# A change to a kernel

A Trainium2 kernel in raw Bass for eight cores. Each change is traced through the code before it is run; then its result is given, and at the end why.

## The inputs

From the reference program:

~~~python
D_MODEL = 1024
BATCH = 8
SEQ = 2048
DEPTH = 4
DEC_BATCH = 128
DEC_SEQ = 1
PAST_LEN = 16384
PAGE_SIZE = 128
CONV_WIDTH = D_MODEL // 2
CONV_HEADS = 8
CONV_K = 3
SSM_WIDTH = D_MODEL // 2
SSM_GROUP = 16
SSM_GROUPS = SSM_WIDTH // SSM_GROUP
SSM_STATE = 64
_FF_RAW = (8 * D_MODEL + 2) // 3
D_FF = ((_FF_RAW + 255) // 256) * 256
N_IN = 3 * CONV_WIDTH + SSM_WIDTH + 2 * D_MODEL
RMS_EPS = 1e-6
DT_MIN = 1e-3
DT_MAX = 1e-1
kernel_name = "gated_conv_s5_hybrid_step"
def setup_inputs(seed: int = 0) -> dict:
    key = jax.random.key(seed)
    ks = jax.random.split(key, 32)
    f32 = jnp.float32
    nrm = lambda k, s, sc: jax.random.normal(k, s, f32) * sc
    lam_im_base = jnp.pi * jnp.arange(SSM_STATE, dtype=f32)
    return {
        "x_prompt": nrm(ks[0], (BATCH, SEQ, D_MODEL), 1.0),
        "x_sample": nrm(ks[1], (DEC_BATCH, DEC_SEQ, D_MODEL), 1.0),
        "state_conv": nrm(ks[2], (DEPTH, DEC_BATCH, CONV_K - 1, CONV_WIDTH), 1.0),
        "state_ssm_re": nrm(ks[3], (DEPTH, DEC_BATCH, SSM_GROUPS, SSM_STATE), 0.5),
        "state_ssm_im": nrm(ks[4], (DEPTH, DEC_BATCH, SSM_GROUPS, SSM_STATE), 0.5),
        "norm1_g": 1.0 + nrm(ks[5], (DEPTH, D_MODEL), 0.02),
        "w_in": nrm(ks[6], (DEPTH, D_MODEL, N_IN), D_MODEL ** -0.5),
        "conv_w": nrm(ks[7], (DEPTH, CONV_K, CONV_WIDTH), CONV_K ** -0.5),
        "conv_b": nrm(ks[8], (DEPTH, CONV_WIDTH), 0.01),
        "ssm_lam_re": -0.5 + nrm(ks[9], (DEPTH, SSM_GROUPS, SSM_STATE), 0.01),
        "ssm_lam_im": lam_im_base + nrm(ks[10], (DEPTH, SSM_GROUPS, SSM_STATE), 0.01),
        "ssm_log_dt": jax.random.uniform(ks[11], (DEPTH, SSM_GROUPS), f32,
                                         math.log(DT_MIN), math.log(DT_MAX)),
        "ssm_b_re": nrm(ks[12], (DEPTH, SSM_GROUPS, SSM_STATE, SSM_GROUP), (2 * SSM_GROUP) ** -0.5),
        "ssm_b_im": nrm(ks[13], (DEPTH, SSM_GROUPS, SSM_STATE, SSM_GROUP), (2 * SSM_GROUP) ** -0.5),
        "ssm_c_re": nrm(ks[14], (DEPTH, SSM_GROUPS, SSM_GROUP, SSM_STATE), SSM_STATE ** -0.5),
        "ssm_c_im": nrm(ks[15], (DEPTH, SSM_GROUPS, SSM_GROUP, SSM_STATE), SSM_STATE ** -0.5),
        "ssm_d": nrm(ks[16], (DEPTH, SSM_WIDTH), 1.0),
        "w_glu": nrm(ks[17], (DEPTH, SSM_WIDTH, SSM_WIDTH), SSM_WIDTH ** -0.5),
        "b_glu": nrm(ks[18], (DEPTH, SSM_WIDTH), 0.01),
        "w_branch": nrm(ks[19], (DEPTH, CONV_WIDTH + SSM_WIDTH, D_MODEL), (D_MODEL // 2) ** -0.5),
        "w_out": nrm(ks[20], (DEPTH, D_MODEL, D_MODEL), (2 * DEPTH * D_MODEL) ** -0.5),
        "norm2_g": 1.0 + nrm(ks[21], (DEPTH, D_MODEL), 0.02),
        "w_gate_up": nrm(ks[22], (DEPTH, D_MODEL, 2 * D_FF), D_MODEL ** -0.5),
        "w_down": nrm(ks[23], (DEPTH, D_FF, D_MODEL), (2 * DEPTH * D_FF) ** -0.5),
        "final_g": 1.0 + nrm(ks[24], (D_MODEL,), 0.02),
    }
~~~

## The kernel

This version passes the check below. Parts that the changes do not touch are left out, as marked.

~~~python
import math
from contextlib import ExitStack
import numpy as np
import concourse.bass as bass
import concourse.mybir as mybir
from concourse.bass_utils import run_bass_kernel_spmd
F32 = mybir.dt.float32
BF16 = mybir.dt.bfloat16
ALU = mybir.AluOpType
AF = mybir.ActivationFunctionType
D = 1024
DEPTH = 4
NS = 16
# ... lines 14 to 62 left out
KINDS = ("proj", "ssm", "sum", "kfp", "par",
         "ut", "vcp", "acc", "ys", "gate", "sig", "silu", "sq", "rstd", "wbf", "bxb", "caf", "kfa", "sstb", "pex",
         "v", "cin", "tap", "ya", "h", "x", "utg", "m", "g", "hbf", "scan", "tw", "cm", "kfd", "fgx", "snew", "pv",
         "msk", "vs", "dd", "snc", "yb", "ysc")
# ... lines 67 to 76 left out
    def wait_ge(self, kind, *key):
        if self.counting:
            return
        v = self.counts.at[(kind,) + key]
        if self.seen.get(kind, 0) < v:
            self.seen[kind] = v
            self.eng.wait_ge(self.counts.sems[kind], v)
# ... lines 84 to 86 left out
    def wait_ge(self, sem, v):
        return self
# ... lines 89 to 112 left out
def build():
    nc = bass.Bass("TRN2", target_bir_lowering=False, dynamic_dma_scratch_size=4096)
    def din(name, shape):
        return nc.dram_tensor(name, list(shape), F32, kind="ExternalInput").ap()
    def dout(name, shape):
        return nc.dram_tensor(name, list(shape), F32, kind="ExternalOutput").ap()
    xp = din("xp", [2, 128, 8, 1024])
    xs = din("xs", [128, 8, NS])
    sst_in = din("sst", [DEPTH, 128, 2, 16, NS])
    scv_in = din("scv", [DEPTH, 128, 2, 4, NS])
    wseq = din("wseq", [DEPTH, 128, WLEN])
    pt_in = din("pt", [128, NPT])
    lam_in = din("lam", [128, 3, 64])
    bst_in = din("bst", [DEPTH, 128, 2, 256])
    bch_in = din("bch", [DEPTH, 4, 32, 512])
    c_in = din("cst", [DEPTH, 128, 2, 256])
    yp = dout("yp", [2, 128, 8, 1024])
    ysm = dout("ysm", [128, 8, NS])
    pconv_o = dout("pconv", [128, DEPTH, 2, 4])
    hc_o = dout("hc", [128, DEPTH, 2, 16])
    sconv_o = dout("sconv_o", [DEPTH, 128, 2, 4, NS])
    ssn_o = dout("ssn_o", [DEPTH, 128, 2, 16, NS])
    chd = nc.dram_tensor("chd", [5, DEPTH, 4, 2, 2, 4, 64], F32, kind="Internal").ap()
    kept = {"w": (8192, BF16), "c": (9216, BF16), "k": (4096, BF16), "t": (4096, F32)}
    kept = {z: nc.dram_tensor("kept_" + z, [DEPTH, 128, n], dt, kind="Internal").ap() for z, (n, dt) in kept.items()}
    es = ExitStack()
    def sb(name, shape, dt=F32):
        return es.enter_context(nc.sbuf_tensor(name, list(shape), dt))
    X = sb("X", [128, 8, NCOL])
    H = sb("H", [128, 8, NCOL], BF16)
    R = sb("R", [128, 16, NCOL], BF16)
    RING = sb("RING", [128, NSLOT, 2048], BF16)
    SCR = sb("SCR", [128, NSCR, 520])
    CIN0 = sb("CIN", [128, 256 + NCOL])
    TW = sb("TW", [128, 2, 16, 128])
    GS = sb("GS", [128, 2, 4, 128])
    HB2 = sb("HBF", [128, 2, 1032], BF16)
    HBF = HB2[:].rearrange("p h (r q k) -> p h r q k", r=2, q=4)
    V = sb("V", [128, 16, 2, 128], BF16)
    VS = sb("VS", [128, 16, NS], BF16)
    WBF = sb("WBF", [128, 2, 2, 16, 128], BF16)
    CAF = sb("CAF", [128, 2, 16, 9, 32], BF16)
    KF = sb("KF", [128, 16, 256], BF16)
    BXB = sb("BXB", [128, 2, 16, 32], BF16)
    PRS = sb("PRS", [128, 5, 512])
    AB = sb("AB", [128, 7, 64])
    HC = sb("HC", [128, DEPTH, 2, 16])
    CONVST = sb("CONVST", [128, DEPTH, 2, 4])
    PT = sb("PT", [128, NPT])
    IDF = sb("IDF", [128, 128])
    ID32 = sb("ID32", [128, 32])
    ONESB = sb("ONESB", [128, 128], BF16)
    MG2 = sb("MG2", [128, 2])
    EPSC = sb("EPSC", [128, 3])
    SST = sb("SST", [128, 2, 16, NS])
    SSTB = sb("SSTB", [128, 2, 16, NS], BF16)
    SNEW = sb("SNEW", [128, 2, 16, NS])
    SCV = sb("SCV", [128, 2, 4, NS])
    CINS = sb("CINS", [128, 4, NS])
    PS = es.enter_context(nc.psum_tensor("ps", [128, 8, 512], F32))
    CH = R[:, 0:2, :].rearrange("p a b -> p (a b)").bitcast(F32)[:, 0:640].rearrange("p (z c) -> p z c", z=10)
    TP = WBF[0:64].rearrange("p a b q c -> p (a b q c)").bitcast(F32)[:, 0:1280].rearrange("p (z c) -> p z c", z=10)
    CIN1 = R[:, 12:16, :].rearrange("p a b -> p (a b)").bitcast(F32)[:, 0:256 + NCOL]
    CINB = (CIN0[:], CIN1)
    CINF = R[:, 12:16, :].rearrange("p a b -> p (a b)").bitcast(F32)[:, 0:2048]
    VF = V[:].rearrange("p q h k -> p (q h k)").bitcast(F32).rearrange("p (f x) -> p f x", f=4)
    HF = [HB2[:, hb, :].bitcast(F32)[:, 0:512] for hb in range(2)]
    PW = (CIN0[:, 0:512], CIN0[:, 512:1024], CINF[:, 0:512], CINF[:, 512:1024])
    PA = (HF[0], HF[1], CINF[:, 1024:1536], CINF[:, 1536:2048])
    def rf32(a, b, n):
        return R[:, a:b, :].rearrange("p a b -> p (a b)").bitcast(F32)[:, 0:n]
    def table_inputs(it):
# ... lines 185 to 191 stand in the diff
                 + [f"{k}{z}" for k in ("keep", "back") for z in "wckt"]
                 + [f"{k}{f}" for k in ("pbt", "pw", "pa4") for f in range(4)])
    sems = {k: es.enter_context(nc.semaphore(f"s_{k}")) for k in KINDS}
    sems.update({k: es.enter_context(nc.semaphore(f"d_{k}")) for k in dma_kinds})
    counts = Counts(sems)
    mark = counts.mark
    state = {"counting": True}
    BANK = {}
    SLOT = {}
    UNIT_END = {}
    def bc(ap, dims, off=0):
        return bass.AP(ap.tensor, ap.offset + off, [list(ap.ap[0])] + [list(x) for x in dims])
    def pcol(name, idx):
        r = PTB[name] + idx
        return PT[:, r:r + 1]
    def half_of(it):
        return it // DEPTH, it % DEPTH
    def blocks(it):
        return BLOCKS[it // DEPTH]
    def has_s(it):
        return it // DEPTH == SAMPLE_HALF
    def x_loaded(W, half, b, c0, n, kt):
        W.wait_ge(f"lx{b}{kt // 4}", half)
        if c0 + n > 1024:
            W.wait_ge("lxs", half)
    WBG = WBF[:].rearrange("p a b q c -> p (a b q c)").bitcast(F32)
    def gate_at(it, j, b, n):
        if it // DEPTH == 0:
            i = (2 * j + b) % 8
            if i < 4:
                return [("wbg", 2 * i + g, WBG[:, 1024 * i + 512 * g:1024 * i + 512 * g + n]) for g in range(2)]
            i -= 4
        else:
            i = (3 * j + b) % 9
            if i < 5:
                return [("wbg", 2 * i + g, WBG[:, 768 * i + 384 * g:768 * i + 384 * g + n]) for g in range(2)]
            i -= 5
        return [("scr", 2 * i + g, SCR[:, 2 * i + g, 0:n]) for g in range(2)]
    def kf_bank(it, r):
        return 7 if it else 4 + r % 4
    def wide(i, c0, n):
        return bc(SCR[:, i, 0:1], [[1, n]], c0)
    TWF = TW[:].rearrange("p r q k -> p (r q k)")
    def sig_at(it, b, mo, n):
        k = 4 * b + mo if it // DEPTH == 0 else (4 * b + mo) % 10
        w = 512 if it // DEPTH == 0 else 384
        return k, TWF[:, w * k:w * k + n]
    def x_before(it, which, kt, b):
        if which == "n2":
            return ("x", it, "wo", kt, b)
        if which == "n1" and it % DEPTH == 0:
            return None
        return ("x", it - 1 if which == "n1" else it, "fd1", kt, b)
    TAILJ = (4, 5, 6, 7)
    def tensor(e):
        W = Waits(e, counts, state["counting"])
        rel = {}
        st = {"u": 0, "banks": list(range(8)), "i": 0}
        def take(b):
            if b in rel:
                W.wait_ge(*rel[b])
            return b
        def ring():
            st["i"] = (st["i"] + 1) % len(st["banks"])
            return take(st["banks"][st["i"]])
        def unit(tag):
            i = st["u"]
            ui = i % NU
            assert UNITS[ui][0] == tag, (tag, UNITS[ui])
            st["u"] = i + 1
            slot = i % NSLOT
            W.wait_ge(f"w{slot}", i)
# ... lines 264 to 297 left out
        def kf_taps(it, r):
            bk = take(kf_bank(it, r))
            W.wait_ge("caf", it, 7, 1)
# ... lines 301 to 309 left out
            rel[bk] = ("kfd", it, r)
        H8 = [(k, k) for k in range(8)]
        def state_in(it, f):
            for bk in (0, 1):
                take(bk)
            if it < DEPTH:
                for hs in range(2):
                    W.wait_ge("wbf", it, 3, hs, 1)
# ... lines 318 to 330 left out
        def state_out(it, f):
# ... lines 332 to 334 left out
            if it < DEPTH:
                W.wait_ge("kfd", it, 7)
# ... lines 337 to 344 left out
            if it < DEPTH:
                W.wait_ge("caf", it, 8, 1)
# ... lines 347 to 558 left out
        def parameters():
            for z in range(10):
# ... lines 561 to 563 left out
                W.wait_ge("pv", "z")
                ins = e.matmul(PS[0:64, bk, 128 * (z % 4):128 * (z % 4) + 128], lhsT=CH[:, z, :], rhs=IDF[:], start=True, stop=True)
                rel[bk] = ("pv", "tp")
            ins.then_inc(*mark("par"))
        W.wait_ge("msk", "aff")
# ... lines 569 to 573 left out
        for it in range(NIT):
# ... lines 575 to 588 left out
    def scalar(e):
        W = Waits(e, counts, state["counting"])
# ... lines 591 to 599 left out
        def norm(it, which, n_id, b, c0, n):
            W.wait_ge("msk", "id")
# ... lines 602 to 623 left out
        def inputs(it):
            if it:
                W.wait_ge("keepw", it - 1)
            for f in range(4):
                for hs in (1, 0):
                    for g2 in range(2):
                        yield ("cm", it, "w", f, hs)
                        W.wait_ge("cm", it, "w", f, hs)
                        src = table_inputs(it)[0 if hs else 1][f]
                        act(WBF[:, hs, :, 4 * f:4 * f + 4, 64 * g2:64 * g2 + 64], src.rearrange("p (z q x) -> p z q x", z=2, q=4), AF.Copy,
                            scale=MG2[:, g2:g2 + 1]).then_inc(*mark("wbf", it, f, hs, g2))
        def outputs_begin(it):
            if it:
                W.wait_ge("keepc", it - 1)
            for g2 in range(2):
                h = slice(64 * g2, 64 * g2 + 64)
                yield ("cm", it, "bx")
                W.wait_ge("cm", it, "bx")
                act(BXB[h, :, :, 16 * g2:16 * g2 + 16], PQ[1][h], AF.Copy).then_inc(*mark("bxb", it, g2))
            yield from outputs(it, 0, 0)
        def outputs(it, m0, m1):
            for m in range(m0, m1 + 1):
                src = STC if m == 0 else PQ[1 + m % 2]
                for g2 in range(2):
                    h = slice(64 * g2, 64 * g2 + 64)
                    yield ("cm", it, "c", m)
                    W.wait_ge("cm", it, "c", m)
                    act(CAF[h, :, :, m, 16 * g2:16 * g2 + 16], src[h], AF.Copy).then_inc(*mark("caf", it, m, g2))
        def tables(it):
            yield from inputs(it)
            yield from outputs_begin(it)
            yield from outputs(it, 1, 8)
        def run(g):
            for _ in g:
                pass
        def kf_taps(it, r):
            if it:
                W.wait_ge("keepk", it - 1)
            W.wait_ge("kfp", it, r)
            act(KF[:, 2 * r:2 * r + 2, 128:256], PS[:, kf_bank(it, r), :].rearrange("p (q c) -> p q c", q=2)[:, :, 128:256], AF.Copy).then_inc(*mark("kfa", it, r, 3))
            for s4 in range(3):
                h = slice(32 * s4, 32 * s4 + 32)
                act(KF[h, 2 * r:2 * r + 2, 32 * s4 + 32:128], PS[h, kf_bank(it, r), :].rearrange("p (q c) -> p q c", q=2)[:, :, 32 * s4 + 32:128],
                    AF.Copy).then_inc(*mark("kfa", it, r, s4))
        def mixer(it):
            half, l = half_of(it)
            blks = blocks(it)
            nb = len(blks)
            if has_s(it):
                W.wait_ge("sst", l)
                act(SSTB[:], SST[:], AF.Copy).then_inc(*mark("sstb", it))
            def v_copy(f, b, c0, n):
                if b == 0:
                    slot(2 * (f % 2), ("cin", it, f, nb - 1), it, "v", f)
                    slot(2 * (f % 2) + 1, ("cin", it, f, nb - 1), it, "v+", f)
                W.wait_ge("proj", it, "v", f, b)
                act(wide(2 * (f % 2), c0, n), PS[:, BANK[it, "v", f, b], 0:n], AF.Copy).then_inc(*mark("vcp", it, f, b))
            def u_copy(f):
                if it:
                    W.wait_ge("ssm", it - 1, 3, "y", 1)
                for i in range(2):
                    W.wait_ge("proj", it, "u", f, i)
                    q = 4 * f + 2 * i
                    act(V[:, q:q + 2, :, :].rearrange("p q h k -> p (q h k)"), PS[:, BANK[it, "u", f, i], :], AF.Copy).then_inc(*mark("ut", it, f, i))
                if has_s(it):
                    W.wait_ge("proj", it, "us", f)
                    if it % DEPTH:
                        W.wait_ge("ssm", it - 1, "sy")
                    for rg in range(4):
                        act(VS[96:128, 4 * f + rg, :], PS[32 * rg:32 * rg + 32, BANK[it, "us", f], 0:NS], AF.Copy).then_inc(*mark("vs", it, f, rg))
            def taps_begin(f):
                i = 4 + 2 * (f % 2)
                slot(i, ("ya", it, f, nb - 1), it, "acc", f)
                slot(i + 1, ("ya", it, f, nb - 1), it, "acc+", f)
                ncol = 1040 if has_s(it) else 1024
                for b in range(nb):
                    W.wait_ge("cin", it, f, b)
                act(wide(i, 0, ncol), CINB[f % 2][:, 256:256 + ncol], AF.Identity, scale=pcol("cw", l * 12 + 8 + f),
                    bias=pcol("cb", l * 4 + f)).then_inc(*mark("acc", it, f))
            def gelu(f):
                if f > 1:
                    for bi in range(2):
                        W.wait_ge("ssm", it, f, "y", bi)
                        act(R[:, UT + f, 512 * bi:512 * bi + 512], PS[:, 2 + bi, :], AF.Gelu).then_inc(*mark("yb", it, f, bi))
                    return
                for rg in range(4):
                    W.wait_ge("ssm", it, f, "y", rg // 2)
                    for s4 in range(4):
                        src = PS[32 * s4:32 * s4 + 32, 2 + rg // 2, 256 * (rg % 2):256 * (rg % 2) + 256].rearrange("p (h k) -> p h k", h=2)
                        dst = bc(R[32 * rg:32 * rg + 32, YS + f, 128 * s4:128 * s4 + 1], [[512, 2], [1, 128]])
                        act(dst, src, AF.Gelu).then_inc(*mark("ys", it, f, rg, s4))
            def gate(j, b, c0, n):
                if j == 0:
                    W.wait_ge("ssm", it, 3, "b")
                    if it < DEPTH:
                        W.wait_ge("keepw", it)
                for (name, (kind, i, at), g) in zip(("ga", "gs"), gate_at(it, j, b, n), range(2)):
                    slot((kind, i) if kind == "wbg" else i, ("m", it, j, b), it, name, j, b)
                    W.wait_ge("proj", it, name, j, b)
                    act(at, PS[:, BANK[it, name, j, b], 0:n], AF.Sigmoid).then_inc(*mark("gate", it, j, b, g))
            for b, (c0, n) in enumerate(blks):
                v_copy(0, b, c0, n)
                v_copy(1, b, c0, n)
# ... lines 727 to 733 stand in the diff
                v_copy(2, b, c0, n)
            taps_begin(2)
            for b, (c0, n) in enumerate(blks):
                v_copy(3, b, c0, n)
            if it:
                gelu(0)
            taps_begin(3)
# ... lines 741 to 751 stand in the diff
                W.wait_ge("ssm", it, "sb")
                if l:
                    W.wait_ge("ssn", it - 1)
                act(SNEW[:].rearrange("p r q t -> p (r q t)"), PS[:, BANK[it, "sb"], :], AF.Copy).then_inc(*mark("snc", it))
                W.wait_ge("ssm", it, "sy")
                for rg in range(4):
                    act(R[32 * rg:32 * rg + 32, YS:YS + 4, 1024:1024 + NS],
                        PS[96:128, BANK[it, "sy"], 0:16 * NS].rearrange("p (f r t) -> p r f t", f=4, r=4)[:, rg], AF.Gelu).then_inc(*mark("ys", it, "s", rg))
            ahead = [(j, b) for j in range(8) for b in range(nb)][:8 if nb == 2 else 9]
            for i, (j, b) in enumerate(ahead):
                gate(j, b, *blks[b])
                if i == nb - 1:
                    gelu(2)
                if i == 2 * nb - 1:
                    gelu(3)
            W.wait_ge("scan", it, 3, "end")
            if it < DEPTH:
                W.wait_ge("keept", it)
            for b, (c0, n) in enumerate(blks):
                for mo in range(4):
                    k, at = sig_at(it, b, mo, n)
                    slot(("tw", k), ("utg", it, b, mo), it, "sig", b, mo)
                    W.wait_ge("proj", it, "glu", b, mo)
                    act(at, PS[:, BANK[it, "glu", b, mo], 0:n], AF.Sigmoid, bias=pcol("bg", l * 4 + mo), scale=1.0).then_inc(*mark("sig", it, b, mo))
            for j, b in [(j, b) for j in range(8) for b in range(nb)][len(ahead):]:
                gate(j, b, *blks[b])
        def ffn(it):
            blks = blocks(it)
            nb = len(blks)
            st = {"k": 0, "step": 0}
            g = tables(it + 1) if it + 1 < DEPTH else None
            nxt = next(g) if g is not None else None
            def step():
                nonlocal nxt
                st["step"] += 1
                for _ in range(2):
                    if nxt is not None and STEP.get(nxt, 999) < st["step"] - 1:
                        nxt = next(g, None)
            def silu(t, b, c0, n):
                i = slot(st["k"] % 5 + 3, ("g", it, t, b), it, "silu", t, b)
                st["k"] += 1
                W.wait_ge("proj", it, "g", t, b)
                act(SCR[:, i, 0:n], PS[:, BANK[it, "g", t, b], 0:n], AF.Silu).then_inc(*mark("silu", it, t, b))
            for pi, (t0, nt) in enumerate(FFN_PASSES):
                k0 = 0
                if pi == 0:
                    for b, (c0, n) in enumerate(blks):
                        for t in range(2):
                            silu(t, b, c0, n)
                    for b, (c0, n) in enumerate(blks):
                        silu(2, b, c0, n)
                    k0 = 3
                for t in range(t0 + k0, t0 + nt):
                    for b, (c0, n) in enumerate(blks):
                        silu(t, b, c0, n)
                        step()
                if pi == 1:
                    while nxt is not None:
                        nxt = next(g, None)
                for j in range(8 if pi == 0 else 4):
                    for b in range(nb):
                        if pi == 0:
                            step()
                        elif nb * j + b < 8 and it + 1 < DEPTH:
                            kf_taps(it + 1, nb * j + b)
        def parameters():
            v = PRS[:].rearrange("p a b -> p (a b)")
            def col(z):
                return v[:, 64 * z:64 * z + 64]
            W.wait_ge("msk", "id")
            W.wait_ge("pv", "in")
            act(col(3), col(2), AF.Exp).then_inc(*mark("pex", "dt"))
            W.wait_ge("pv", "th")
# ... lines 825 to 831 left out
        for it in range(NIT):
# ... lines 833 to 845 left out
    def vector(e):
        W = Waits(e, counts, state["counting"])
# ... lines 848 to 857 left out
        def norm(it, which, n_id, b, c0, n, kts=range(8)):
# ... lines 859 to 885 left out
            e.tensor_copy(TW[:, 0, :, 0:1], AB[:, 4, q0:q0 + 16].rearrange("p (q o) -> p q o", o=1)).then_inc(*own())
            yield
            e.tensor_copy(TW[:, 1, :, 0:1], AB[:, 5, q0:q0 + 16].rearrange("p (q o) -> p q o", o=1)).then_inc(*own())
            done()
            n_ = 1
            tb = PRS[:].rearrange("p a b -> p (a b)")
            while n_ < 128:
                z1 = tb[:, 0:16 * n_].rearrange("p (q k) -> p q k", q=16)
                z2 = tb[:, 1024:1024 + 16 * n_].rearrange("p (q k) -> p q k", q=16)
                ar_, ai_ = TW[:, 0, :, 0:n_], TW[:, 1, :, 0:n_]
                br_ = bc(TW[:, 0, :, n_ - 1:n_], [[128, 16], [0, n_]])
                bi_ = bc(TW[:, 1, :, n_ - 1:n_], [[128, 16], [0, n_]])
                yield
                tt(z1, ar_, br_, ALU.mult).then_inc(*own())
                yield
                tt(z2, ai_, bi_, ALU.mult).then_inc(*own())
                yield
                done()
                tt(TW[:, 0, :, n_:2 * n_], z1, z2, ALU.subtract).then_inc(*own())
                done()
                yield
                tt(z1, ar_, bi_, ALU.mult).then_inc(*own())
                yield
                tt(z2, ai_, br_, ALU.mult).then_inc(*own())
                yield
                done()
                tt(TW[:, 1, :, n_:2 * n_], z1, z2, ALU.add).then_inc(*(own() if n_ < 64 else mark("tw", it)))
                done()
                if n_ == 64:
                    W.wait_ge("tw", it)
                n_ *= 2
            yield
        def cmul(it, out, s, mr, mi, *name):
            P, Q = PQ[3], PQ[4]
            yield
            tt(P, s, mr, ALU.mult).then_inc(*own())
            yield
            tt(Q, bass.AP(s.tensor, s.offset + 256, [list(s.ap[0]), [-256, 2], [1, 256]]), mi, ALU.mult).then_inc(*own())
            yield
            done()
            tt(out[:, 0, :], P[:, 0, :], Q[:, 0, :], ALU.subtract).then_inc(*own())
            yield
            tt(out[:, 1, :], P[:, 1, :], Q[:, 1, :], ALU.add).then_inc(*mark("cm", it, *name))
            STEP["cm", it, *name] = st["step"]
            W.wait_ge("cm", it, *name)
        def inputs(it):
            for f in range(4):
                B_, P_, A_ = (t[f] for t in table_inputs(it))
                pb, pw = (t.rearrange("p (z x) -> p z x", z=2) for t in (B_, P_))
                W.wait_ge(f"pbt{f}", it)
                W.wait_ge(f"pw{f}", it)
                yield from cmul(it, pb, pb, bc(P_, [[0, 2], [1, 256]]), bc(P_, [[0, 2], [1, 256]], 256), "w", f, 1)
                W.wait_ge(f"pa4{f}", it)
                yield from cmul(it, pw, pb, bc(A_, [[0, 2], [1, 256]]), bc(A_, [[0, 2], [1, 256]], 256), "w", f, 0)
        def v4(t):
            return t.rearrange("p z (q c) -> p z q c", q=16)
        def cmul_s(it, out, s, zr, zi, conj, *name):
            P, Q = PQ[3], PQ[4]
            q0 = 16 * (it % DEPTH)
            def cmr(z):
                return bc(AB[:, z, q0:q0 + 16], [[0, 2], [1, 16], [0, 16]])
            yield
            tt(v4(P), v4(s), cmr(zr), ALU.mult).then_inc(*own())
            yield
            sw = bass.AP(s.tensor, s.offset + 256, [list(s.ap[0]), [-256, 2], [16, 16], [1, 16]])
            tt(v4(Q), sw, cmr(zi), ALU.mult).then_inc(*own())
            yield
            done()
            tt(out[:, 0, :], P[:, 0, :], Q[:, 0, :], ALU.add if conj else ALU.subtract).then_inc(*own())
            yield
            tt(out[:, 1, :], P[:, 1, :], Q[:, 1, :], ALU.subtract if conj else ALU.add).then_inc(*mark("cm", it, *name))
            STEP["cm", it, *name] = st["step"]
# ... lines 958 to 971 stand in the diff
                    W.wait_ge("bxb", it, 1)
                if m > 2:
                    W.wait_ge("caf", it, m - 2, 1)
                yield from cmul_s(it, PQ[1 + m % 2], STC if m == 1 else PQ[1 + (m - 1) % 2], 0, 1, True, "c", m)
        def skips(it):
            yield
            done()
            r0 = PTB["d"] + 16 * (it % DEPTH)
            tt(PRS[:, 3, :].rearrange("p (q c) -> p q c", q=16), bc(ID32[:, 0:1], [[0, 16], [1, 32]]), bc(PT[:, r0:r0 + 1], [[1, 16], [0, 32]]),
               ALU.mult).then_inc(*mark("dd", it))
        def tables(it):
            yield from turns(it)
            yield from inputs(it)
            yield from outputs_begin(it)
            yield from outputs(it, 1, 8)
            yield from skips(it)
        def run(g):
            for _ in g:
                pass
        def kf_skip(it, r):
            W.wait_ge("dd", it)
            W.wait_ge("kfa", it, r, 2)
            for s4 in range(4):
                h = slice(32 * s4, 32 * s4 + 32)
                m = mark("kfd", it, r) if s4 == 3 else own()
                tt(KF[h, 2 * r:2 * r + 2, 32 * s4:32 * s4 + 32], PS[h, kf_bank(it, r), :].rearrange("p (q c) -> p q c", q=2)[:, :, 32 * s4:32 * s4 + 32],
                   PRS[h, 3, :].rearrange("p (q c) -> p q c", q=16)[:, 2 * r:2 * r + 2, :], ALU.add).then_inc(*m)
        def mixer(it):
            half, l = half_of(it)
            blks = blocks(it)
            nb = len(blks)
            sample = has_s(it)
            def cin(f):
                for b, (c0, n) in enumerate(blks):
                    cin1(f, b, c0, n)
            def cin1(f, b, c0, n):
                W.wait_ge("proj", it, "c", f, b)
                W.wait_ge("vcp", it, f, b)
                if f > 1 or it:
                    before = (it, f - 2) if f > 1 else (it - 1, f + 2)
                    W.wait_ge("acc", *before)
                    W.wait_ge("tap", *before)
                tt(CINB[f % 2][:, 256 + c0:256 + c0 + n], PS[:, BANK[it, "c", f, b], 0:n], wide(2 * (f % 2), c0, n), ALU.mult).then_inc(*mark("cin", it, f, b))
            def taps(f):
                CB = CINB[f % 2]
                w0, w1 = pcol("cw", l * 12 + f), pcol("cw", l * 12 + 4 + f)
                acc = wide(4 + 2 * (f % 2), 0, NCOL)
                def row(a):
                    return CB[:, 128 * a:128 * a + 256].rearrange("p (r k) -> p r k", r=2)
                W.wait_ge("cin", it, f, nb - 1)
                e.tensor_copy(row(0)[:, :, 1:128], row(8)[:, :, 0:127]).then_inc(*own())
                e.tensor_copy(row(0)[:, :, 0:1], CONVST[:, l, :, f:f + 1]).then_inc(*own())
                done()
                e.tensor_copy(CONVST[:, l, :, f:f + 1], row(8)[:, :, 127:128]).then_inc(*own())
                W.wait_ge("acc", it, f)
                stt(acc[:, 0:1024], CB[:, 128:1152], w1, acc[:, 0:1024], ALU.mult, ALU.add).then_inc(*own())
                done()
                if sample:
                    sa = acc[:, 1024:1040]
                    if f == 0 and it % DEPTH:
                        W.wait_ge("scs1", it - 1)
                    e.tensor_copy(CINS[:, f, :], CB[:, 1280:1296]).then_inc(*mark("tap", it, f, "s"))
                    W.wait_ge("scv", l)
                    stt(sa, SCV[:, 1, f, :], w1, sa, ALU.mult, ALU.add).then_inc(*own())
                    done()
                    stt(sa, SCV[:, 0, f, :], w0, sa, ALU.mult, ALU.add).then_inc(*own())
                stt(acc[:, 0:1024], CB[:, 0:1024], w0, acc[:, 0:1024], ALU.mult, ALU.add).then_inc(*mark("tap", it, f))
            def ya(f):
                acc = wide(4 + 2 * (f % 2), 0, NCOL)
                done()
                W.wait_ge("tap", it, f)
                for b, (c0, n) in enumerate(blks):
                    W.wait_ge("proj", it, "zb", f, b)
                    tt(R[:, YA + f, c0:c0 + n], acc[:, c0:c0 + n], PS[:, BANK[it, "zb", f, b], 0:n], ALU.mult).then_inc(*mark("ya", it, f, b))
            def scan(f):
# ... lines 1047 to 1060 left out
                if f == 0:
                    if it < DEPTH:
                        W.wait_ge("kfd", it, 7)
                else:
                    W.wait_ge("scan", it, f - 1, "end")
                tt(v1, psg, Cb, ALU.mult).then_inc(*mark("scan", it, f, "v1"))
                tt(v2, psx, Sb, ALU.mult).then_inc(*mark("scan", it, f, "v2"))
                W.wait_ge("scan", it, f, "v2")
                tt(GS[:, 0], v1[:, 0], v2[:, 0], ALU.add).then_inc(*mark("scan", it, f, "g0"))
                tt(GS[:, 1], v1[:, 1], v2[:, 1], ALU.subtract).then_inc(*mark("scan", it, f, "g1"))
            def scan_rest(f):
                hb = f % 2
                qs = slice(4 * f, 4 * f + 4)
                if f > 1:
                    W.wait_ge("ssm", it, f - 2, "y", 1)
                e.tensor_copy(HBF[:, hb, :, :, 0:1], HC[:, l, :, qs].rearrange("p r (q o) -> p r q o", o=1)).then_inc(*own())
                W.wait_ge("scan", it, f, "g1")
                for ri in range(2):
                    for q in range(4):
                        e.tensor_tensor_scan(
                            out=GS[:, ri, q, :], data0=bc(AB[:, 6, 16 * l + 4 * f + q:16 * l + 4 * f + q + 1], [[0, 128]]), data1=GS[:, ri, q, :],
                            initial=HC[:, l, ri, 4 * f + q:4 * f + q + 1], op0=ALU.mult, op1=ALU.add).then_inc(*own())
            def scan_end(f):
                hb = f % 2
                qs = slice(4 * f, 4 * f + 4)
                v1 = PRS[:, 0:2, :].rearrange("p r (q k) -> p r q k", q=4)
                v2 = PRS[:, 2:4, :].rearrange("p r (q k) -> p r q k", q=4)
                Cb = bc(TW[:, 0, qs, :], [[0, 2], [128, 4], [1, 128]])
                Sb = bc(TW[:, 1, qs, :], [[0, 2], [128, 4], [1, 128]])
                g0 = GS[:, 0, 0, 0:1]
                gx = bass.AP(g0.tensor, g0.offset + 512, [list(g0.ap[0]), [-512, 2], [128, 4], [1, 128]])
                done()
                tt(v1, GS[:, :, :, :], Cb, ALU.mult).then_inc(*own())
                tt(v2, gx, Sb, ALU.mult).then_inc(*own())
                done()
                tt(HBF[:, hb, 0, :, 1:129], v1[:, 0], v2[:, 0], ALU.subtract).then_inc(*mark("hbf", it, f, 0))
                tt(HBF[:, hb, 1, :, 1:129], v1[:, 1], v2[:, 1], ALU.add).then_inc(*mark("hbf", it, f, 1))
                def o1(t):
                    return t[:, :, 127]
                tt(HC[:, l, 0, qs], o1(v1[:, 0]), o1(v2[:, 0]), ALU.subtract).then_inc(*own())
                tt(HC[:, l, 1, qs], o1(v1[:, 1]), o1(v2[:, 1]), ALU.add).then_inc(*mark("scan", it, f, "end"))
            def gather(f):
                W.wait_ge("yb", it, f, 1)
                for rg in range(4):
                    for s4 in range(4):
                        src = R[32 * s4:32 * s4 + 32, UT + f, 256 * rg:256 * rg + 256].rearrange("p (h k) -> p h k", h=2)
                        dst = bc(R[32 * rg:32 * rg + 32, YS + f, 128 * s4:128 * s4 + 1], [[512, 2], [1, 128]])
                        e.tensor_copy(dst, src).then_inc(*mark("ysc", it, f, 4 * rg + s4))
            def sample_ssm():
                ar = bc(AB[:, 0, 16 * l:16 * l + 16], [[1, 16], [0, NS]])
                ai = bc(AB[:, 1, 16 * l:16 * l + 16], [[1, 16], [0, NS]])
                t1 = PRS[:, 0, 0:256].rearrange("p (q t) -> p q t", t=NS)
                t2 = PRS[:, 0, 256:512].rearrange("p (q t) -> p q t", t=NS)
                W.wait_ge("sst", l)
                W.wait_ge("scan", it, 3, "end")
                W.wait_ge("snc", it)
                for ri in range(2):
                    tt(t1, SST[:, ri], ar, ALU.mult).then_inc(*own())
                    tt(t2, SST[:, 1 - ri], ai, ALU.mult).then_inc(*own())
                    done()
                    tt(SNEW[:, ri], SNEW[:, ri], t1, ALU.add).then_inc(*own())
                    done()
                    tt(SNEW[:, ri], SNEW[:, ri], t2, ALU.subtract if ri == 0 else ALU.add).then_inc(*(mark("snew", it) if ri else own()))
                    if ri == 0:
                        done()
            def merge(j, b, c0, n):
                (_, _, ga), (_, _, gs) = gate_at(it, j, b, n)
                W.wait_ge("gate", it, j, b, 1)
                W.wait_ge("proj", it, "oa", j, b)
                tt(ga, ga, PS[:, BANK[it, "oa", j, b], 0:n], ALU.mult).then_inc(*mark("m", it, j, b, "a"))
                W.wait_ge("proj", it, "ob", j, b)
                tt(gs, gs, PS[:, BANK[it, "ob", j, b], 0:n], ALU.mult).then_inc(*mark("m", it, j, b, "b"))
                W.wait_ge("m", it, j, b, "b")
                tt(R[:, MT[j], c0:c0 + n], ga, gs, ALU.add).then_inc(*mark("m", it, j, b))
            for b, (c0, n) in enumerate(blks):
                cin1(0, b, c0, n)
                cin1(1, b, c0, n)
# ... lines 1138 to 1158 stand in the diff
                    scan_end(f)
            else:
                taps(1)
                scan(0)
                scan_rest(0)
                ya(0)
                scan_end(0)
                ya(1)
                scan(1)
                scan_rest(1)
                cin(2)
                taps(2)
                scan_end(1)
                cin(3)
                scan(2)
                scan_rest(2)
                taps(3)
                ya(2)
                ya(3)
                scan_end(2)
                scan(3)
                scan_rest(3)
                scan_end(3)
            gather(2)
            gather(3)
            if sample:
                sample_ssm()
            for b, (c0, n) in enumerate(blks):
                for mo in range(4):
                    W.wait_ge(*(("ys", it, mo, 3, 3) if mo < 2 else ("ysc", it, mo, 15)))
                    if c0 + n > 1024:
                        W.wait_ge("ys", it, "s", 3)
                    W.wait_ge("sig", it, b, mo)
                    tt(R[:, UT + mo, c0:c0 + n], R[:, YS + mo, c0:c0 + n], sig_at(it, b, mo, n)[1], ALU.mult).then_inc(*mark("utg", it, b, mo))
            for j in range(8):
                for b, (c0, n) in enumerate(blks):
                    merge(j, b, c0, n)
        def tail(it, what, which, n_it, n_id):
            blks = blocks(it)
            nb = len(blks)
            for b, (c0, n) in enumerate(blks):
                for j in TAILJ[:2]:
                    add_x(it, what, j, b, c0, n)
                if b == 0:
                    for j in TAILJ[2:]:
                        add_x(it, what, j, b, c0, n)
                else:
                    pc0, pn = blks[b - 1]
                    norm(n_it, which, n_id, b - 1, pc0, pn, range(0, 2))
                    add_x(it, what, TAILJ[2], b, c0, n)
                    norm(n_it, which, n_id, b - 1, pc0, pn, range(2, 4))
                    add_x(it, what, TAILJ[3], b, c0, n)
                    norm(n_it, which, n_id, b - 1, pc0, pn, range(4, 8))
            if which != "n2":
                norm(n_it, which, n_id, nb - 1, *blks[nb - 1])
        def ffn(it):
            blks = blocks(it)
            nb = len(blks)
            st["step"] = 0
            g = tables(it + 1) if it + 1 < DEPTH else None
            def step(n):
                st["step"] += 1
                if g is not None:
                    for _ in range(n):
                        next(g, None)
            def glu(t, t0, b, c0, n):
                i = SLOT[it, "silu", t, b]
                W.wait_ge("silu", it, t, b)
                W.wait_ge("proj", it, "up", t, b)
                tt(R[:, t - t0, c0:c0 + n], SCR[:, i, 0:n], PS[:, BANK[it, "up", t, b], 0:n], ALU.mult).then_inc(*mark("g", it, t, b))
            for pi, (t0, nt) in enumerate(FFN_PASSES):
                k0 = 0
# ... lines 1231 to 1253 left out
        def parameters():
# ... lines 1255 to 1263 left out
            e.tensor_copy(v[:, 0:192], AB[:, 4:7, :].rearrange("p a b -> p (a b)")).then_inc(*mark("pv", "in"))
            W.wait_ge("pv", "in")
            W.wait_ge("pex", "dt")
            tt(a, lr, dt, ALU.mult).then_inc(*own())
            tt(th, li, dt, ALU.mult).then_inc(*mark("pv", "th"))
# ... lines 1269 to 1319 left out
            e.tensor_copy(col(19), CH[:, 9, :]).then_inc(*mark("pv", "z"))
# ... lines 1321 to 1324 left out
            e.tensor_copy(TP[:, 8:10, :], PS[0:64, 7, 0:256].rearrange("p (z c) -> p z c", z=2)).then_inc(*mark("pv", "tp"))
# ... lines 1326 to 1328 left out
        W.wait_ge("msk")
        e.tensor_reduce(out=MG2[:], in_=IDF[:].rearrange("p (r g c) -> p g r c", r=4, g=2), axis=mybir.AxisListType.XY, op=ALU.add).then_inc(*own())
        e.tensor_reduce(out=ID32[:], in_=IDF[:].rearrange("p (r c) -> p c r", r=4), axis=mybir.AxisListType.X, op=ALU.add).then_inc(*mark("pv", "mg"))
        norm(0, "n1", 0, 1, *blocks(0)[1])
        for it in range(NIT):
# ... lines 1334 to 1349 left out
    def gpsimd(e):
        W = Waits(e, counts, state["counting"])
# ... lines 1352 to 1359 left out
        e.memset(IDF[:], 0.0).then_inc(*mark("msk", "id"))
        W.wait_ge("msk", "id")
        e.affine_select(out=IDF[:], in_=IDF[:], pattern=[[-1, 128]], compare_op=ALU.not_equal, fill=1.0, base=0, channel_multiplier=1).then_inc(*mark("msk", "aff"))
# ... lines 1363 to 1369 left out
        e.memset(KF[:], 0.0).then_inc(*mark("msk"))
# ... lines 1371 to 1373 left out
    def sync(e):
        W = Waits(e, counts, state["counting"])
# ... lines 1376 to 1408 left out
        def keep(it):
            W.wait_ge("tw", it)
            e.dma_start(out=kept["t"][it], in_=tiles["t"]).then_inc(*mark("keept", it, by=16))
            W.wait_ge("wbf", it, 3, 0, 1)
            e.dma_start(out=kept["w"][it], in_=tiles["w"]).then_inc(*mark("keepw", it, by=16))
            W.wait_ge("caf", it, 8, 1)
            e.dma_start(out=kept["c"][it], in_=tiles["c"]).then_inc(*mark("keepc", it, by=16))
            W.wait_ge("kfa", it, 7, 2)
            W.wait_ge("kfd", it, 7)
# ... lines 1418 to 1435 left out
        def sample_in(it):
# ... lines 1437 to 1442 left out
            e.dma_start(out=SST[:], in_=sst_in[l]).then_inc(*mark("sst", l, by=16))
# ... lines 1444 to 1446 left out
        def sample_out(it):
# ... lines 1448 to 1451 left out
            e.dma_start(out=ssn_o[l], in_=SNEW[:]).then_inc(*mark("ssn", it, by=16))
# ... lines 1453 to 1456 left out
        W.wait_ge("pv", "tp")
# ... lines 1458 to 1464 left out
        for it in range(NIT):
# ... lines 1466 to 1569 left out
~~~

## The check

Each version is built for the chip and then run in the instruction-level simulator with its race detector on. The run must end, and the outputs must be finite and agree with the reference within bounds. A version can fail by a data race, a semaphore race, a deadlock, NaN or inf, wrong values, a read of memory that it has not written, or a refusal by the build. The simulator fills memory that was never written with NaN and refuses most reads of bytes that still belong to an earlier tile.

## Change 1, to the kernel above

~~~diff
--- before.py
+++ after.py
@@ -185,7 +185,7 @@
         if it:
             return [VF[:, f, :] for f in range(4)], PW, PA
         return ([rf32(4, 8, 2048)[:, 512 * f:512 * f + 512] for f in range(4)], [rf32(8, 12, 2048)[:, 512 * f:512 * f + 512] for f in range(4)],
-                (HF[0], HF[1], rf32(2, 3, 512), rf32(3, 4, 512)))
+                (HF[0], HF[1], SST[:].rearrange("p r q t -> p (r q t)"), SNEW[:].rearrange("p r q t -> p (r q t)")))
     dma_kinds = ([f"w{i}" for i in range(NSLOT)] + [f"lx{b}{k}" for b in range(3) for k in range(2)]
                  + ["lxs", "lam", "pt", "bst", "cst", "sst", "scv",
                     "chd", "yst", "ystb", "scs0", "scs1", "ssn", "out"]
@@ -727,7 +727,14 @@
             taps_begin(0)
             u_copy(0)
             taps_begin(1)
+            if it == 0:
+                W.wait_ge("msk")
+                W.wait_ge("pv", "mg")
+                run(outputs_begin(0))
+                run(outputs(0, 1, 1))
             u_copy(1)
+            if it == 0:
+                run(outputs(0, 2, 8))
             u_copy(2)
             u_copy(3)
             for b, (c0, n) in enumerate(blks):
@@ -741,11 +748,9 @@
             if it:
                 gelu(1)
             else:
-                W.wait_ge("msk")
-                W.wait_ge("pv", "mg")
-                run(tables(0))
                 for r in range(8):
                     kf_taps(0, r)
+                run(inputs(0))
                 gelu(0)
                 gelu(1)
             if has_s(it):
@@ -958,14 +963,12 @@
             W.wait_ge("cm", it, *name)
         def outputs_begin(it):
             W.wait_ge("bst", it)
-            W.wait_ge("wbf", it, 2, 0, 1)
             yield from cmul_s(it, PQ[1], STB, 2, 3, False, "bx")
             yield
             W.wait_ge("cst", it)
             e.tensor_scalar(out=STC[:, 1, :], in0=STC[:, 1, :], scalar1=-1.0, scalar2=None, op0=ALU.mult, op1=ALU.bypass).then_inc(*mark("cm", it, "c", 0))
             STEP["cm", it, "c", 0] = st["step"]
             W.wait_ge("cm", it, "c", 0)
-            W.wait_ge("wbf", it, 3, 0, 1)
         def outputs(it, m0, m1):
             for m in range(m0, m1 + 1):
                 if m == 2:
@@ -1138,21 +1141,22 @@
             taps(0)
             if it == 0:
                 taps(1)
+                run(outputs_begin(0))
+                run(outputs(0, 1, 8))
                 ya(0)
                 ya(1)
+                W.wait_ge("caf", 0, 8, 1)
                 run(turns(0))
                 cin(2)
                 taps(2)
                 cin(3)
                 taps(3)
-                run(inputs(0))
                 ya(2)
                 ya(3)
-                run(outputs_begin(0))
-                run(outputs(0, 1, 8))
                 run(skips(0))
                 for r in range(8):
                     kf_skip(0, r)
+                run(inputs(0))
                 for f in range(4):
                     scan(f)
                     scan_rest(f)
~~~

### Trace

1. Hunks in order.
 - `table_inputs(0)`: the last two `PA` buffers move from R rows 2 and 3 to SST and SNEW (each 2·16·16 = 512 fp32).
 - Scalar `mixer(0)`: `outputs_begin`, m=0 and m=1 run after `taps_begin(1)`; m=2..8 run after `u_copy(1)`.
 - Scalar, later: `kf_taps` 0..7 now precede `inputs(0)`.
 - Vector `outputs_begin`: two `wbf` waits go.
 - Vector `mixer(0)`: outputs run before `ya(0)`, a `caf` wait precedes `turns`, and `inputs(0)` follows the eight `kf_skip`.

2. SST and SNEW shapes: `p r q t -> p (r q t)` gives [128, 512], the width that `bc(A_, ..., 256)` needs (256 real, 256 imaginary). Is either in use at iteration 0? The nine-way rotation of `gate_at` with width 384 belongs to half 1, which has the extra block, so samples run there. `mixer(0)` therefore does not read SST for samples. What orders the DMA filling SST with samples stands in omitted lines; its ordering after `inputs(0)` cannot be checked.

3. Why R rows 2 and 3 were vacated: `ya(2)` and `ya(3)` now write `R[:, YA + f]` before `inputs(0)`. YA's constant is omitted. `gelu`, which writes R rows, stays after scalar `inputs(0)`. HF lies in HBF, first written by `scan_rest(0)`, after vector `inputs(0)`.

4. Scalar against vector, outputs: vector marks cm bx, then c0, c1, and so on. At m=3 it waits `caf` (1,1), which scalar marks before `u_copy(1)`. At m=4 it waits caf (2,1), after `u_copy(1)`. Can that circle? `u_copy(1)` waits only for proj u 1, and vector's next work is `ya(0)`. A cycle would require tensor to need `ya` before u 1; its order is omitted, and no printed line closes a cycle. m=8 waits caf (6,1), printed and satisfiable.

5. Semaphore counts: cm is marked by vector in the order bx, c0..c8, w; scalar consumes in that order. `seen` is per kind and monotone, so the later w waits are really issued. `wbf` and `caf` have separate semaphores. BXB and CAF are preceded by `W.wait_ge("msk")`; MG2 by pv mg.

6. The turns after outputs: `tb` covers columns 0..2047, PRS rows 0..3. Scalar still reads `PQ[1]` and `PQ[2]` for m=7 and 8; the added `W.wait_ge("caf", 0, 8, 1)` covers those reads if PQ is in PRS. Vector's last cm wait covers its own reads of P and Q.

7. KF chain: tensor waits `caf` (7,1), scalar `kf_taps` waits kfp, vector `kf_skip` waits dd and kfa, and tensor reuses a bank on kfd. None needs wbf. `state_in` waits for wbf, and `inputs(0)` on both engines follows the KF work. The chain progresses.

8. Removed wbf waits: at iteration 0, keeping them would have put outputs behind inputs, a circle. For later iterations, inputs write VF, PW and PA while outputs write PQ and STC. PQ's definition is omitted, yet PRS has five rows of 512, `PQ[3]` and `PQ[4]` have shape [2, 256], and nothing printed overlaps VF, PW or PA.

9. New neighbour on vector: `kf_skip(0,7)` reads `PRS[h, 3, :]`, for s4 0..3, the last marking kfd. Next is `inputs(0)`: it waits `pbt0` and `pw0`, both DMA counts, then issues `tt(P, s, mr, ALU.mult)` with P = `PQ[3]`. If PQ is PRS by rows, that overwrites the diagonal row. Does anything order the write after the reads? `cmul` calls `done()` only after P and Q are issued. No kfd wait precedes it.

10. Is queue order sufficient? Printed code says same-engine write-after-read is waited for: `cin1` waits its own `tap` before rewriting CINB, `taps` calls `done()` between reading and rewriting CONVST, and `scan(0)` has `W.wait_ge("kfd", it, 7)` before v2 overwrites PRS rows 2 and 3. That kfd wait now comes after `inputs(0)`, too late for the first P write. The Trainium skill says the VectorE queue is FIFO but that its drain is no data-visibility fence; it does not promise completion of kf_skip first. In the earlier order dd was written after inputs, so this pair did not exist.

11. Weighing: progress and values trace through, subject to omitted tensor and sync lines. The exposed place is the first P write of `inputs(0)` against the last reads of PRS row 3, with the guarding kfd wait now behind it. A race report there is the likeliest failure; the aliasing of PQ and the detector's treatment of same-engine order leave doubt.

Verdict before the run: it fails with a data race (chance of passing: 40 in 100).

### Result

The version failed with a data race.

~~~text
RaceCondition: Single-core race (core 0)
WRITE(PRS) without proper synchronization with prior op READ(PRS) which is DVE instruction #240, but this WRITE is only synchronized with DVE instructions through #239.
Prior Instruction I-33109 : DVE TensorTensor out=[dt.bfloat16@KF_set+2048:[[4096, 32], [256, 2], [1, 32]]] in=[dt.float32@ps_set+2048:[[4096, 32], [256, 2], [1, 32]], dt.float32@PRS_set+1792:[[2560, 32], [1, 64]]] op=AluOpType.add  update:S[s_v]++1
Current Instruction I-33130 : DVE TensorTensor out=[dt.float32@PRS_set+1536:[[2560, 128], [1, 512]]] in=[dt.float32@R_set+2080:[[8320, 128], [1, 512]], dt.float32@R_set+4160:[[8320, 128], [0, 2], [1, 256]]] op=AluOpType.mult  update:S[s_v]++1
~~~

## Trying a fix

Steps 9 to 11 found it: #240, reading at PRS_set+1792, is `kf_skip(0, 4)`, s4 0, in row 3; I-33130, writing from PRS_set+1536, is the first P write of `inputs(0)`. Ordering reaches only #239. A kfd 7 wait before `inputs(0)` covers all eight groups.

~~~diff
--- before.py
+++ after.py
@@ -1157,4 +1157,5 @@
                 for r in range(8):
                     kf_skip(0, r)
+                W.wait_ge("kfd", 0, 7)
                 run(inputs(0))
                 for f in range(4):
~~~

The wait covers the last diagonal add, and through the in-order Vector queue the earlier ones, before P is rewritten. It asks only for work already issued, so it closes no circle, and it adds no increment. The later kfd wait in `scan(0)` becomes redundant. What remains is a hidden fault: the loads into SST and SNEW, or an omitted tensor or sync wait that relied on the old order. Chance of passing: 70 in 100.

The patched version passed the check.

The patched version passed, so the race is gone and no second fault showed under the check; the patched version was not run on a chip. The wait cures the fault and moves the order that `scan(0)` already asked for to the front of `inputs(0)`. The try's remark that the later kfd wait in `scan(0)` becomes redundant is about iteration 0: in iterations 1 to 3 the same line still issues a wait before v2 rewrites row 3. The change's hunks stay, and no run tested them one by one.

## Why change 1 failed

The deciding rule comes from the race detector: a write needs a completion wait that covers the last read, or an explicit drain after that read, and position in one VectorE queue supplies neither. Before the change `inputs(0)` ran ahead of `skips(0)`, and the next rewrite of the row, v2 of `scan(0)`, stood behind the kfd wait.

Whether a chip would give wrong values here was not shown, since no version ran on one. The Trainium skill's VectorE page describes a start-to-start gap after each op, warns that it is no data-visibility fence, and measures same-engine reads after writes as stale; the pair here is a write after a read.

The trace in hindsight. The trace's verdict was right, and by the real cause. Steps 9 and 10 decided it. The message confirms the alias of `PQ[3]` with row 3, which step 9 left conditional because PQ's definition is not printed. Step 9 named `kf_skip(0,7)`, while the read in the message belongs to an earlier pass of the same loop, so the naming was narrow, not untrue. One sentence of step 8 is false: `inputs` does not write PA, which `cmul` only reads through `A_`; it writes `pb` and `pw`, and as scratch `PQ[3]` and `PQ[4]`. Steps 2, 3, 4, 6 and 8 rested partly on left-out lines; the patched version keeps those hunks and passes, so under the check their doubts did not come true.

To carry over. When a block that writes shared scratch is moved to follow a reader of that scratch on the same VectorE queue, find the completion wait between the last read and the first write, and check that it was not left behind the moved block.
